# A change to a kernel

A Trainium2 kernel in raw Bass. Each change is traced through the code before it is run; then its result is given, and at the end why.

## The inputs

From the reference program:

~~~python
D_MODEL = 1024
BATCH = 1
SEQ = 1024
DEPTH = 1
HEAD_DIM = 64
D_MIX = D_MODEL
D_CONV = D_MIX // 2
D_ATTN = D_MIX - D_CONV
N_HEADS = D_ATTN // HEAD_DIM
CONV_WIDTH = 3
DILATED_BRANCHES = ((128, 1), (512, 4), (2048, 16))
BLOCK = 128
D_FF = ((-(-8 * D_MODEL // 3) + 255) // 256) * 256
D_IN = 3 * D_CONV + 3 * D_ATTN
EPS = 1e-6
N_META = 16
GRID_W = 64
Q_BLOCK = 128
A_HEADS = 8
A_HEAD_DIM = 64
A_QK_WIDTH = A_HEADS * 2 * A_HEAD_DIM
A_V_WIDTH = A_HEADS * 2 * A_HEAD_DIM
B_HEADS = 8
B_KV_HEADS = 2
B_GROUP = B_HEADS // B_KV_HEADS
B_HEAD_DIM = 128
B_Q_WIDTH = B_HEADS * B_HEAD_DIM
B_KV_WIDTH = B_KV_HEADS * B_HEAD_DIM
ROPE_THETA = 10000.0
SPLITS = (A_QK_WIDTH, A_QK_WIDTH, A_V_WIDTH, B_Q_WIDTH, B_KV_WIDTH, B_KV_WIDTH, D_MODEL, D_MODEL)
IN_WIDTH = sum(SPLITS)
N_EXPERTS = 16
EXPERT_FF = 512
CAPACITY_FACTOR = 2
_drawn_inputs = setup_inputs
def setup_inputs(seed=0):
    out = dict(first_inputs(seed))
    for name, value in second_inputs(seed + 1).items():
        if name != "x":
            out[name + "_2"] = value
    return out
def setup_inputs(seed=0):
    import zlib
    import numpy as np
    out = dict(_drawn_inputs(seed))
    spreads = {}
    factors = {'g_mix_2': 4.924,
     'lambda_q1_2': 8.0,
     'lambda_k1_2': 4.605,
     'lambda_q2_2': 4.027,
     'lambda_k2_2': 3.119,
     'g_subln_2': 8.0,
     'g_qnorm_2': 8.0,
     'g_knorm_2': 8.0,
     'g_ffn_2': 5.292}
    for name, (base, spread) in spreads.items():
        noise = np.random.default_rng([zlib.crc32(name.encode()), seed]).standard_normal(out[name].shape)
        drawn = base * np.exp(spread * noise) if base else spread * noise
        out[name] = __import__('jax').numpy.asarray(drawn.astype(out[name].dtype))
    for name, factor in factors.items():
        out[name] = (out[name] * factor).astype(out[name].dtype)
    return out
~~~

## The kernel

This version passes the check below. Parts that the changes do not touch are left out, as marked.

~~~python
from contextlib import ExitStack
import concourse.bass as bass
import numpy as np
from concourse import mybir
F32 = mybir.dt.float32
F32R = mybir.dt.float32r
U32 = mybir.dt.uint32
ALU = mybir.AluOpType
ACT = mybir.ActivationFunctionType
AX = mybir.AxisListType.X
P = 128
D = 1024
KD = D // P
T1 = 1024
META = 16
T2 = T1 + META
CH = 348
TP = 3 * CH
NT = T1 // P
BANK = 512
# ... lines 21 to 23 left out
HD = 64
# ... lines 25 to 35 left out
HB = 128
NE = 16
# ... lines 38 to 45 left out
CREDIT = 1
# ... lines 47 to 52 left out
def host_constants():
# ... lines 54 to 57 left out
    for half in (0, 64):
# ... lines 59 to 67 left out
    half = HB // 2
# ... lines 69 to 78 left out
def build(nc, A, out):
    ctx = ExitStack()
    with ctx:
# ... lines 82 to 86 left out
        def put(name, shape, dt=F32):
            t = at(name, shape, base[0], dt)
            base[0] += -(-size(shape) // 32) * 32
            return t
        class Overlay:
            def __init__(self, start, end):
                self.at, self.end = start, end
            def put(self, name, shape, dt=F32):
                t = at(name, shape, self.at, dt)
                self.at += -(-size(shape) // 32) * 32
                assert self.at <= self.end, (name, self.at, self.end)
                return t
        def sem(name):
            return ctx.enter_context(nc.semaphore(name))
# ... lines 101 to 111 left out
        small = put("small_sb", [P, 64])
# ... lines 113 to 119 left out
        norm0 = base[0]
# ... lines 121 to 124 left out
        xT_at = base[0]
# ... lines 126 to 131 left out
        o = Overlay(scratch, yT_at)
        x_in = o.put("x_in", [P, NT, D])
        meta_in = o.put("meta_in", [META, D])
        o = Overlay(xT_at, yT_at)
# ... lines 136 to 150 left out
        hid = at("hid", [P, NF, T1], xT_at)
        assert xT_at + 4 * NF * T1 <= yT_at
        hid_hi = [at(f"hid_hi{j}", [P, T1], uT_at + j * 8192, F32R) for j in range(4)]
        hid_lo = [at(f"hid_lo{j}", [P, T1], uT_at + j * 8192 + 4096, F32R) for j in range(4)]
        silu1 = sq
        x2T = at("x2T", [P, KD, TP], yT_at)
        oaT = at("oaT", [P, HEADS, TP], xT_at)
        o = Overlay(scratch, top)
        o_tok = o.put("o_tok", [P, NT + 1, D])
# ... lines 160 to 172 stand in the diff
        q_grp = o.put("q_grp", [P, GROUP, T2])
        swapped = o.put("swapped", [P, T2])
        cos = o.put("cos_sb", [P, T2])
        sin = o.put("sin_sb", [P, T2])
        kTb = o.put("kTb", [P, T2])
        Vb = o.put("Vb", [P, NT + 1, HB])
        qs = o.put("qs", [P, T2])
        EB = [o.put(f"EB{j}", [P, T2]) for j in range(2)]
        PTb = [o.put(f"PTb{j}", [P, NT + 1, P]) for j in range(2)]
        o = Overlay(ob_end, top)
        mergedT = o.put("mergedT", [P, KD, TP])
        h_row = [at(f"h_row{j}", [P, D], ring0 + j * 4096) for j in range(2)]
        u_row = [at(f"u_row{j}", [P, D], ring0 + 8192 + j * 4096) for j in range(2)]
        o = Overlay(scratch, top)
# ... lines 187 to 195 left out
        router = o.put("router_sb", [P, KD, NE])
        aff = o.put("aff", [P, NT + 1, NE])
        affT = o.put("affT", [NE, T2])
        best = o.put("best", [NE, 8 * ROUNDS])
        where = o.put("where", [NE, 8 * ROUNDS], U32)
        where_f = o.put("where_f", [NE, 8 * ROUNDS])
        pick = [o.put("pick_a", [P, NE], U32), o.put("pick_b", [REST, NE], U32)]
        pick_g = [o.put("pick_g_a", [P, 1], U32), o.put("pick_g_b", [REST, 1], U32)]
        pick_s = [o.put("pick_s_a", [P, 1], U32), o.put("pick_s_b", [REST, 1], U32)]
        weight = [o.put("weight_a", [P, NE]), o.put("weight_b", [REST, NE])]
        fin = [at(f"fin{j}", [P, D], xT_at + j * 4096) for j in range(NT)]
# ... lines 207 to 209 left out
        PS = ctx.enter_context(nc.psum_tensor("PS", [P, 8, BANK], F32))
        def bank(b, n=BANK, start=0, rows=P):
            return PS[0:rows, b, start:start + n]
        def banks(b, n, width):
            return PS[:, b:b + n, 0:width]
        def wide(b, n, rows=P):
            return PS[0:rows, :, :].rearrange("p b n -> p (b n)")[:, b * BANK:b * BANK + n]
        def thirds(t):
            return t.rearrange("p (n w) -> p n w", w=CH)
        x_keep = nc.dram_tensor("x_keep", (P, KD, TP), F32, kind="Internal").ap()
        h_rows = nc.dram_tensor("h_rows", (T2, D), F32, kind="Internal").ap()
        u_rows = nc.dram_tensor("u_rows", (T2, D), F32, kind="Internal").ap()
        def cols(w, tile):
            return w[bass.ds(tile, 1)].rearrange("a p c n -> p (a c) n")
        lasting = """seen eye_ld const_ld gain_ld lam_ld eps_set pad_set gain_set lam_dot lam_exp lam_done dist_ld keep_st keep_ld as_init""".split()
        first_block = """meta_ld bias_ld x_t x_act x_dve w_ld0 w_ld1 w_rounded w_split w_used n_hi n_lo
# ... lines 226 to 235 stand in the diff
        first_sems = {n: nc.alloc_semaphore(name=n) for n in first_block}
        S.update(first_sems)
        ring_ld = [sem(f"ring_ld{j}") for j in range(6)]
        xin_lds = [sem(f"xin_ld{j}") for j in range(NT)]
        N = {s: sem(f"norm_{s}") for s in ("sq", "acc", "ss", "sd", "r", "h")}
        def load(sp, j, src):
            sp.dma_start(ring[j][:, :, :], src).then_inc(ring_ld[j], 16)
        def norm_root(act, k, width, src, n_banks, w):
# ... lines 244 to 248 left out
            act.activation(sd[:, 0:width].rearrange("p (n w) -> p n w", w=w), banks(0, n_banks, w), ACT.Sqrt,
                           scale=1.0 / D, bias=eps[:, :]).then_inc(N["sd"], 1)
        def norm_total(dve, k, width):
            for c in range(KD):
# ... lines 253 to 255 left out
                else:
                    dve.wait_ge(N["acc"], k * KD + c)
                    dve.tensor_tensor(acc[:, 0:width], acc[:, 0:width], sq[c % 2][:, 0:width], ALU.add).then_inc(N["acc"], 1)
            dve.wait_ge(N["sd"], k + 1)
            dve.reciprocal(rs[:, 0:width], sd[:, 0:width]).then_inc(N["r"], 1)
            dve.wait_ge(N["r"], k + 1)
        def normed(dve, k, dst, src, c, width):
            return dve.scalar_tensor_tensor(dst, src[:, c, 0:width], gains[:, NORM_GAINS[k] + c:NORM_GAINS[k] + c + 1], rs[:, 0:width],
                                            ALU.mult, ALU.mult)
# ... lines 265 to 268 left out
        def norm_split(dve, k, src):
            norm_total(dve, k, T1)
            for c in range(KD + 1):
# ... lines 272 to 275 left out
                if c:
                    dve.wait_ge(S["n_hi"], k * KD + c)
                    dve.tensor_tensor(u_lo[:, c - 1, :], tmp[(c - 1) % 2][:, :], u_hi[:, c - 1, :], ALU.subtract).then_inc(S["n_lo"], 1)
        def norm_round(act, k):
            for c in range(KD):
                act.wait_ge(N["h"], k * KD + c + 1)
                act.activation(u_hi[:, c, :], tmp[c % 2][:, :], ACT.Copy).then_inc(S["n_hi"], 1)
        def seen(engine):
            engine.sem_inc(S["seen"], 1)
        mm = nc.tensor.matmul
# ... lines 286 to 329 left out
        with nc.Block() as block:
# ... lines 331 to 370 left out
            def _(act):
# ... lines 372 to 388 left out
                with act.Fori(0, DCT) as p:
# ... lines 390 to 406 left out
                    def exp(u):
                        nk = (u // 2 + 1) * P
                        act.wait_ge(S["a1_max"], 2 * NS * p + 2 * last_chunk[u // 2] + u % 2 + 1)
                        if u >= 4:
                            act.wait_ge(S["a1_rd"], 16 * p + u - 3)
                        act.activation(E1[u % 4][:, 0:nk], E1[u % 4][:, 0:nk], ACT.Exp, scale=-1.0, bias=small[:, u % 4:u % 4 + 1],
                                       accum_out=small[:, 4 + u % 4:5 + u % 4]).then_inc(S["a1_e"], 1)
# ... lines 414 to 473 left out
            def _(dve):
# ... lines 475 to 493 left out
                with dve.Fori(0, DCT) as p:
                    k0 = p * 3 + 1
# ... lines 496 to 521 left out
                    def scores(s):
                        t, kc = chunks[s]
                        k0, k1 = kc * BANK, min((kc + 1) * BANK, (t + 1) * P)
                        for a in range(2):
                            u = 2 * t + a
                            part, low = small[:, 20 + u % 4:21 + u % 4], small[:, u % 4:u % 4 + 1]
# ... lines 528 to 536 left out
                    def result(u):
                        dve.wait_ge(S["a1_e"], 16 * p + u + 1)
                        dve.reciprocal(small[:, 16 + u % 4:17 + u % 4], small[:, 4 + u % 4:5 + u % 4]).then_inc(S["a1_rd"], 1)
                        dve.wait_ge(S["a1_rd"], 16 * p + u + 1)
                        dve.wait_ge(S["a1_o"], NU * p + last_turn[u] + 1)
                        dve.tensor_scalar(y_tok[:, u // 2, bass.ds(p * P + (u % 2) * HD, HD)], bank(7, HD), small[:, 16 + u % 4:17 + u % 4],
                                          None, ALU.mult).then_inc(S["a1_y"], 1)
# ... lines 544 to 628 left out
            def _(pe):
# ... lines 630 to 649 left out
                with pe.Fori(0, DCT) as p:
# ... lines 651 to 672 left out
                    def scores(s):
                        t, kc = chunks[s]
                        k0, k1 = kc * BANK, min((kc + 1) * BANK, (t + 1) * P)
# ... lines 676 to 776 left out
        with nc.Block() as block:
            @block.sync
            def _(sp):
# ... lines 780 to 835 left out
                for t in range(NT + 1):
                    rows = P if t < NT else META
                    r0 = META + t * P if t < NT else 0
                    sp.wait_ge(S["hr_c"], 2 * (t + 1))
                    sp.dma_start(h_rows[r0:r0 + rows, :], h_row[t % 2][0:rows, :]).then_inc(row_st[t % 2], 16)
                    sp.wait_ge(S["ur_c"], 2 * (t + 1))
# ... lines 842 to 851 left out
                sp.wait_ge(S["ur_t"], 2 * (NT + 1))
                sp.dma_start(g_fin[:, :], A["g_final_2"].rearrange("(a n) -> a n", a=1).broadcast_to([P, D])).then_inc(S["gfin_ld"], 16)
                sp.wait_ge(S["ex_add_a"], 16 * NE)
                sp.wait_ge(S["ex_add_b"], 16 * NE)
# ... lines 856 to 862 left out
            def _(pool):
                pool.wait_ge(S["dist_ld"], 16)
                with pool.Fori(0, HEADS) as h:
                    pool.wait_ge(S["aa_max"], h * (2 * NT + 2) + CREDIT)
                    seen(pool)
                    pool.tensor_scalar(biasH[:, :], biasH[:, :], 0.5, None, ALU.mult).then_inc(S["aa_bias"], 1)
                for g in range(KV):
                    with pool.Fori(0, GROUP) as j:
# ... lines 871 to 873 left out
                        pool.tensor_copy(qs[:, :], q_grp[:, bass.ds(j, 1), :].rearrange("p a n -> p (a n)")).then_inc(S["bb_qs"], 1)
# ... lines 875 to 878 left out
                def gather(e):
                    for r in range(2):
                        pool.tensor_copy(pick_g[r][:, :], pick[r][:, bass.ds(e, 1)]).then_inc(S["ex_pick_g"], 1)
                    pool.wait_ge(S["ex_pick_g"], e * 2 + 2)
                    seen(pool)
                    for r, done in enumerate(("ex_xa", "ex_xb")):
                        pool.indirect_dma_start(xs[r][:, :], None, u_rows, bass.IndirectOffsetOnAxis(ap=pick_g[r][:, :], axis=0)).then_inc(S[done], 16)
                def scatter(e):
                    for r in range(2):
                        pool.tensor_copy(pick_s[r][:, :], pick[r][:, bass.ds(e, 1)]).then_inc(S["ex_pick_s"], 1)
                    pool.wait_ge(S["ex_pick_s"], e * 2 + 2)
                    for r, (rows, done) in enumerate((("ex_ra", "ex_add_a"), ("ex_rb", "ex_add_b"))):
                        pool.wait_ge(S[rows], e * 2 + 2 + CREDIT)
                        seen(pool)
                        pool.indirect_dma_start(h_rows, bass.IndirectOffsetOnAxis(ap=pick_s[r][:, :], axis=0), y_row[r][:, :], None,
                                                compute_op=ALU.add).then_inc(S[done], 16)
# ... lines 895 to 898 left out
                with pool.Fori(0, NE - 1) as e:
                    pool.wait_ge(S["ex_xt"], e * 3 + 3)
                    gather(e + 1)
                    scatter(e)
                scatter(NE - 1)
            @block.scalar
            def _(act):
                act.wait_ge(S["as_init"], 1)
# ... lines 907 to 913 stand in the diff
                    act.wait_ge(S["aa_v"], 3 * h + 3)
                    act.activation(Va[0:META, NT, :], bank(0, P, 0, META), ACT.Copy).then_inc(S["aa_vs"], 1)
                    def take_pt(t):
                        m = P if t < NT else META
                        act.wait_ge(S["aa_t"], 9 * h + t + 1)
                        if t >= 2:
                            act.wait_ge(S["aa_o"], 9 * h + t - 1)
                        act.activation(PTa[t % 2][:, 0:NT, 0:m], wide(5, NT * P).rearrange("p (j n) -> p j n", n=P)[:, :, 0:m], ACT.Copy).then_inc(S["aa_pt"], 1)
                        act.activation(PTa[t % 2][0:META, NT, 0:m], bank(7, m, 256, META), ACT.Copy).then_inc(S["aa_pt9"], 1)
                    def square(t):
                        m = P if t < NT else META
                        act.wait_ge(S["aa_y"], 9 * h + t + 1 + CREDIT)
# ... lines 926 to 944 stand in the diff
                for t in range(NT + 1):
                    m = P if t < NT else META
                    act.wait_ge(S["as_t"], 2 * t + 1)
                    act.activation(oaT[:, 0:4, t * P:t * P + m], bank(4 * (t % 2)).rearrange("p (c n) -> p c n", n=P)[:, :, 0:m], ACT.Copy,
                                   scale=g_heads[:, G_SUBI:G_SUBI + 1]).then_inc(S["as_o"], 1)
                    act.wait_ge(S["as_t"], 2 * t + 2)
                    act.activation(oaT[:, 4:8, t * P:t * P + m], bank(4 * (t % 2) + 1).rearrange("p (c n) -> p c n", n=P)[:, :, 0:m], ACT.Copy,
                                   scale=g_heads[:, G_SUBI:G_SUBI + 1]).then_inc(S["as_o"], 1)
                for g in range(KV):
                    v0, z0 = 3 * g, g * (GROUP + 1)
                    for n in range(2):
                        act.wait_ge(S["ob_v"], v0 + n + 1)
                        act.activation(Vb[:, 4 * n:4 * n + 4, :], bank(6 + n).rearrange("p (t n) -> p t n", n=P), ACT.Copy).then_inc(S["ob_vs"], 1)
                    act.wait_ge(S["ob_v"], v0 + 3)
                    act.activation(Vb[0:META, NT, :], bank(5, P, 0, META), ACT.Copy).then_inc(S["ob_vs"], 1)
                    def raw(n):
# ... lines 961 to 967 left out
                        act.activation(thirds(acc[:, :]), banks(3 * (n % 2), 3, CH), ACT.Copy, scale=gain).then_inc(S["ob_raw"], 1)
                        act.activation(thirds(sq[0][:, :]), banks(3 * (n % 2), 3, CH), ACT.Square).then_inc(S["ob_sq"], 1)
                    def root(n):
# ... lines 971 to 974 left out
                        act.activation(sd[:, 0:T1], wide(6, T1), ACT.Sqrt, scale=1.0 / HB, bias=eps[:, :]).then_inc(S["ob_sd"], 1)
                        act.activation(sd[:, T1:T2], bank(3 * (n % 2) + 2, META, 384), ACT.Sqrt, scale=1.0 / HB, bias=eps[:, :]).then_inc(S["ob_sd"], 1)
# ... lines 977 to 979 left out
                    with act.Fori(0, GROUP) as j:
                        def head(j):
                            return (g * GROUP + j) * 9
                        def take_pt(t):
# ... lines 984 to 987 left out
                            act.activation(PTb[t % 2][:, 0:NT, 0:m], wide(5, NT * P).rearrange("p (j n) -> p j n", n=P)[:, :, 0:m], ACT.Copy).then_inc(S["bb_pt"], 1)
                            act.activation(PTb[t % 2][0:META, NT, 0:m], bank(7, m, 256, META), ACT.Copy).then_inc(S["bb_pt9"], 1)
                        for t in range(NT + 1):
                            m = P if t < NT else META
                            act.wait_ge(S["bb_max"], head(j) + t + 1)
                            act.activation(EB[t % 2][0:m, :], EB[t % 2][0:m, :], ACT.Exp, scale=-1.0, bias=small[0:m, 24 + t % 2:25 + t % 2],
                                           accum_out=small[0:m, 26 + t % 2:27 + t % 2]).then_inc(S["bb_e"], 1)
                            if t >= 1:
                                take_pt(t - 1)
                        take_pt(NT)
                with act.Fori(0, KD) as d:
                    for k, (z, done, used) in enumerate((("mg_ga", "mg_sa", "mg_ma"), ("mg_gb", "mg_sb", "mg_mb"))):
                        act.wait_ge(S[z], d + 1)
                        act.wait_ge(S[used], d + CREDIT)
# ... lines 1002 to 1008 stand in the diff
                    for buf, first, src, done, st in ((h_row, 6, "hr_t", "hr_c", 0), (u_row, 2, "ur_t", "ur_c", 2)):
                        if t >= 2:
                            act.wait_ge(row_st[st + t % 2], 16 * (t // 2))
                        for n in range(2):
                            act.wait_ge(S[src], 2 * t + n + 1)
                            act.activation(buf[t % 2][0:rows, n * BANK:(n + 1) * BANK], bank(first + n, BANK, 0, rows), ACT.Copy).then_inc(S[done], 1)
                act.sem_inc(S["ex_rb"], CREDIT)
                with act.Fori(0, NE) as e:
# ... lines 1017 to 1021 left out
                    for n in range(2):
                        act.wait_ge(S["ex_r"], e * 2 + n + 1)
                        seen(act)
                        act.activation(y_row[1][:, n * BANK:(n + 1) * BANK], bank(5 + n, BANK, 0, REST), ACT.Copy,
                                       scale=weight[1][:, bass.ds(e, 1)]).then_inc(S["ex_rb"], 1)
                for t in range(NT):
                    act.wait_ge(xin_lds[t], 32)
                    act.activation(fin_sq[:, :], fin[t][:, :], ACT.Square, accum_out=fin_s[:, 0, t:t + 1]).then_inc(S["fin_q"], 1)
                    act.wait_ge(S["fin_q"], t + 1)
                    act.activation(fin_s[:, 1, t:t + 1], fin_s[:, 0, t:t + 1], ACT.Sqrt, scale=1.0 / D, bias=eps[:, :]).then_inc(S["fin_sd"], 1)
            @block.vector
            def _(dve):
                for n in ("aa_max", "aa_y", "mg_ma", "mg_mb", "ex_ra"):
                    dve.sem_inc(S[n], CREDIT)
                for n in ("ex_h", "w2_x"):
                    dve.sem_inc(S[n], 2 * CREDIT)
                dve.wait_ge(S["keep_st"], 48)
# ... lines 1039 to 1061 stand in the diff
                            dve.tensor_tensor_reduce(e[0:m, T1:T2], bank(4, META, META * k, m), zero[0:m, :].broadcast_to([m, META]), -1.0, part,
                                                     ALU.add, ALU.min, low).then_inc(S["aa_max"], 1)
                    def combine(t):
# ... lines 1065 to 1070 stand in the diff
                        dve.wait_ge(S["aa_sm"], 27 * h + 3 * t + 2)
# ... lines 1072 to 1088 stand in the diff
                for t in range(NT + 1):
                    m = P if t < NT else META
                    o3 = o_tok[0:m, t, :].rearrange("p (h n) -> p h n", n=P)
                    dve.tensor_tensor(o3, o3, ss2[0:m, t, :].unsqueeze(2).broadcast_to([m, HEADS, P]), ALU.mult).then_inc(S["as_n"], 1)
                dve.wait_ge(S["rope_ld"], 32)
                for g in range(KV):
                    z0 = g * (GROUP + 1)
                    for n in range(GROUP + 1):
# ... lines 1097 to 1103 left out
                        dve.tensor_tensor(sq[1][:, 0:T2], acc[:, 0:T2], cos[:, :], ALU.mult).then_inc(S["ob_m"], 1)
                        dve.wait_ge(S["ob_sd"], 2 * i + 2)
                        dve.reciprocal(rs[:, 0:T2], sd[:, 0:T2]).then_inc(S["ob_r"], 1)
                        dve.wait_ge(S["ob_sw"], i + 1)
                        for k in range(3):
                            w = min(CH, T2 - k * CH)
                            c = slice(k * CH, k * CH + w)
                            if i and k == 0:
                                dve.wait_ge(S["ob_m3"], i)
                            ins = dve.tensor_tensor(swapped[:, c], bank(3 * (n % 2) + k, w), sin[:, c], ALU.mult)
# ... lines 1114 to 1116 left out
                        dve.tensor_tensor(swapped[:, :], swapped[:, :], sq[1][:, 0:T2], ALU.add).then_inc(S["ob_m3"], 1)
                        dve.wait_ge(S["ob_m3"], i + 1)
                        dve.wait_ge(S["ob_r"], i + 1)
                        dve.tensor_tensor(dst, swapped[:, :], rs[:, 0:T2], ALU.mult).then_inc(S["ob_q"], 1)
                    with dve.Fori(0, GROUP) as j:
                        def head(j):
                            return (g * GROUP + j) * 9
                        def scores(t):
                            m = P if t < NT else META
                            e = EB[t % 2]
                            part, low = small[0:m, 28 + t % 2:29 + t % 2], small[0:m, 24 + t % 2:25 + t % 2]
# ... lines 1128 to 1131 left out
                            dve.tensor_tensor_reduce(e[0:m, 0:T1], wide(2 * (t % 2), T1, m), zero[0:m, :].broadcast_to([m, T1]), -1.0, BIG, ALU.add, ALU.min,
                                                     part).then_inc(S["bb_part"], 1)
                            dve.wait_ge(S["bb_part"], head(j) + t + 1)
                            seen(dve)
                            dve.tensor_tensor_reduce(e[0:m, T1:T2], bank(4, META, META * (t % 2), m), zero[0:m, :].broadcast_to([m, META]), -1.0, part,
                                                     ALU.add, ALU.min, low).then_inc(S["bb_max"], 1)
                        def divide(t):
# ... lines 1139 to 1141 left out
                            dve.reciprocal(r, small[0:m, 26 + t % 2:27 + t % 2]).then_inc(S["bb_rd"], 1)
                            dve.wait_ge(S["bb_rd"], head(j) + t + 1)
                            dve.tensor_scalar(EB[t % 2][0:m, :], EB[t % 2][0:m, :], r, None, ALU.mult).then_inc(S["bb_p"], 1)
                        def result(t):
                            m = P if t < NT else META
                            dve.wait_ge(S["bb_o"], head(j) + t + 1)
                            dve.tensor_copy(obT[:, bass.ds(g * GROUP + j, 1), t * P:t * P + m].rearrange("p a n -> p (a n)"), bank(7, m)).then_inc(S["bb_ob"], 1)
                        for t in range(NT + 1):
                            scores(t)
                            if t >= 2:
                                result(t - 2)
                            divide(t)
                        result(NT - 1)
                        result(NT)
                dve.memset(oaT[:, :, T2:TP], 0.0).then_inc(S["pad_set"], 1)
                dve.memset(obT[:, :, T2:TP], 0.0).then_inc(S["pad_set"], 1)
                with dve.Fori(0, KD) as d:
                    m = mergedT[:, bass.ds(d, 1), :].rearrange("p a (n w) -> p (a n) w", w=CH)
                    dve.wait_ge(S["mg_sa"], d + 1)
                    dve.wait_ge(S["mg_ya"], d + 1)
                    dve.tensor_tensor(m, thirds(sq[0][:, :]), banks(3, 3, CH), ALU.mult).then_inc(S["mg_ma"], 1)
                    dve.wait_ge(S["mg_sb"], d + 1)
                    dve.wait_ge(S["mg_yb"], d + 1)
                    dve.tensor_tensor(thirds(acc[:, :]), thirds(sq[1][:, :]), banks(3, 3, CH), ALU.mult).then_inc(S["mg_mb"], 1)
                    dve.wait_ge(S["mg_mb"], d + 1 + CREDIT)
                    dve.wait_ge(S["mg_ma"], d + 1 + CREDIT)
                    dve.tensor_tensor(m, m, thirds(acc[:, :]), ALU.add).then_inc(S["mg_tmp"], 1)
                dve.wait_ge(S["keep_ld"], 48)
                with dve.Fori(0, KD // 2) as i:
                    for j in range(2):
                        dve.wait_ge(S["w2_z"], 2 * i + j + 1)
# ... lines 1173 to 1200 stand in the diff
                    dve.wait_ge(S["tk_max"], r + 1)
                    dve.max_index(where[:, e8], best[:, e8], affT[:, :]).then_inc(S["tk_idx"], 1)
                    if r < ROUNDS - 1:
                        dve.wait_ge(S["tk_idx"], r + 1)
                        dve.match_replace(affT[:, :], best[:, e8], affT[:, :], -1.0).then_inc(S["tk_rep"], 1)
                        dve.wait_ge(S["tk_rep"], r + 1)
                dve.wait_ge(S["tk_idx"], ROUNDS)
                dve.tensor_copy(where_f[:, :], where[:, :]).then_inc(S["tk_f"], 1)
                dve.wait_ge(S["tk_t"], 1)
                for r, rows in enumerate((P, REST)):
                    dve.tensor_copy(pick[r][:, :], bank(0, NE, 2 * r * NE, rows)).then_inc(S["tk_c"], 1)
                    dve.tensor_copy(weight[r][:, :], bank(0, NE, (2 * r + 1) * NE, rows)).then_inc(S["tk_c"], 1)
                dve.wait_ge(S["tk_c"], 4)
                with dve.Fori(0, NE) as e:
# ... lines 1215 to 1217 left out
                    for j in range(EK):
                        dve.wait_ge(S["ex_s"], e * EK + j + 1)
                        dve.wait_ge(S["ex_u"], e * EK + j + 1)
                        dve.tensor_tensor(hidT[:, j, :], silu_e[j % 2][:, :], bank(4 + 2 * (j % 2), CAP), ALU.mult).then_inc(S["ex_h"], 1)
# ... lines 1222 to 1225 left out
                    for n in range(2):
                        dve.wait_ge(S["ex_r"], e * 2 + n + 1)
                        dve.tensor_scalar(y_row[0][:, n * BANK:(n + 1) * BANK], bank(3 + n), weight[0][:, bass.ds(e, 1)], None, ALU.mult).then_inc(S["ex_ra"], 1)
                dve.wait_ge(S["gfin_ld"], 16)
                for t in range(NT):
                    dve.wait_ge(S["fin_sd"], t + 1)
                    dve.reciprocal(fin_s[:, 2, t:t + 1], fin_s[:, 1, t:t + 1]).then_inc(S["fin_r"], 1)
                    dve.wait_ge(S["fin_r"], t + 1)
                    dve.scalar_tensor_tensor(fin[t][:, :], fin[t][:, :], fin_s[:, 2, t:t + 1], g_fin[:, :], ALU.mult, ALU.mult).then_inc(S["fin_o"], 1)
            @block.tensor
            def _(pe):
# ... lines 1237 to 1239 left out
                with pe.Fori(0, HEADS) as h:
                    pe.wait_ge(ring_ld[0], 16 * h + 16 * before[0] + 16)
                    project(ring[0], uT, 0, 3, CH).then_inc(S["aa_q"], 1)
                    pe.wait_ge(ring_ld[1], 16 * h + 16 * before[1] + 16)
                    project(ring[1], uT, 3, 3, CH).then_inc(S["aa_k"], 1)
                    pe.wait_ge(ring_ld[2], 16 * h + 16 * before[2] + 16)
                    for n in range(3):
                        if n == 1:
# ... lines 1248 to 1253 stand in the diff
                                last = mm(bank(6 + n if n < 2 else 0, P, (t % 4) * P, m), uT[:, c, t * P:t * P + m], ring[2][:, c, :],
                                          start=(c == 0), stop=(c == KD - 1))
                        last.then_inc(S["aa_v"], 1)
# ... lines 1257 to 1274 stand in the diff
                        pe.wait_ge(S["aa_c"], 9 * h + t + 1)
                        if m < P:
                            seen(pe)
                        for j in range(NT):
                            turn(bank(5 + j // 4, m, (j % 4) * P), e[0:m, j * P:(j + 1) * P], m)
                        if t >= 1:
                            pe.wait_ge(S["aa_y"], 9 * h + t + CREDIT)
                            if m < P:
                                seen(pe)
                        turn(bank(7, m, 256, META), e[0:m, T1:T2], m).then_inc(S["aa_t"], 1)
                    def values(t):
                        m = P if t < NT else META
                        pe.wait_ge(S["aa_pt"], 9 * h + t + 1)
                        pe.wait_ge(S["aa_pt9"], 9 * h + t + 1)
                        for j in range(NT):
                            mm(bank(7, P, 0, m), PTa[t % 2][:, j, 0:m], Va[:, j, :], start=(j == 0), stop=False)
                        mm(bank(7, P, 0, m), PTa[t % 2][0:META, NT, 0:m], Va[0:META, NT, :], start=False, stop=True).then_inc(S["aa_o"], 1)
# ... lines 1292 to 1299 left out
                for t in range(NT + 1):
                    m = P if t < NT else META
                    pe.wait_ge(S["as_n"], t + 1)
                    for half in range(2):
                        if t >= 2:
                            pe.wait_ge(S["as_o"], 2 * (t - 2) + half + 1)
# ... lines 1306 to 1310 left out
                for g in range(KV):
# ... lines 1312 to 1322 left out
                    def normed(n):
# ... lines 1324 to 1332 left out
                        mm(bank(first + 2, META, 384), ones[:, :], sq[0][:, T1:T2], start=True, stop=True).then_inc(S["ob_ss"], 1)
# ... lines 1334 to 1338 left out
                    for n in range(GROUP + 1):
# ... lines 1340 to 1348 left out
                        project(ring[5 if n else 4], uT, 3 * (n % 2), 3, CH).then_inc(S["ob_z"], 1)
# ... lines 1350 to 1352 left out
                    with pe.Fori(0, GROUP) as j:
                        def head(j):
                            return (g * GROUP + j) * 9
                        def scores(t):
# ... lines 1357 to 1366 left out
                            mm(bank(4, META, META * (t % 2), m), qs[:, t * P:t * P + m], kTb[:, T1:T2], start=True, stop=True).then_inc(S["bb_s"], 1)
                        def turn_probs(t):
# ... lines 1369 to 1378 left out
                            turn(bank(7, m, 256, META), EB[t % 2][0:m, T1:T2], m).then_inc(S["bb_t"], 1)
                        def values(t):
# ... lines 1381 to 1385 left out
                            mm(bank(7, m), Vb[0:META, NT, :], PTb[t % 2][0:META, NT, 0:m], start=False, stop=True).then_inc(S["bb_o"], 1)
# ... lines 1387 to 1397 left out
                with pe.Fori(0, KD) as d:
                    for k, (src, z, first, free) in enumerate(((uT, "mg_ga", 0, None), (oaT, "mg_ya", 3, "mg_mb"), (uT, "mg_gb", 0, "mg_sa"), (obT, "mg_yb", 3, "mg_ma"))):
# ... lines 1400 to 1408 left out
                        project(ring[k], src, first, 3, CH).then_inc(S[z], 1)
                before = [KV, KV * GROUP]
                pe.wait_ge(S["mg_tmp"], KD)
                with pe.Fori(0, KD // 2) as i:
                    for j in range(2):
                        pe.wait_ge(ring_ld[4 + j], 16 * i + 16 * before[j] + 16)
                        pe.wait_ge(S["w2_x"], 2 * i + j - 1 + 2 * CREDIT)
                        project(ring[4 + j], mergedT, 3 * j, 3, CH).then_inc(S["w2_z"], 1)
                norm_sum(pe, 3, 3, CH)
                pe.wait_ge(S["router_ld"], 16)
                pe.wait_ge(N["h"], 4 * KD)
                for t in range(NT + 1):
                    m = P if t < NT else META
                    for c in range(KD):
                        last = mm(bank(0, NE, t * NE, m), uT[:, c, t * P:t * P + m], router[:, c, :], start=(c == 0), stop=(c == KD - 1))
                last.then_inc(S["lg_z"], 1)
                def rows(t):
                    m = P if t < NT else META
                    for src, first, done, free in ((xT, 6, "hr_t", "hr_c"), (uT, 2, "ur_t", "ur_c")):
                        for n in range(2):
                            if t:
                                pe.wait_ge(S[free], 2 * (t - 1) + n + 1)
                            for c in range(4):
                                last = turn(bank(first + n, P, c * P, m), src[:, 4 * n + c, t * P:t * P + m])
# ... lines 1433 to 1439 stand in the diff
                    if t in (3, 7, 8):
                        last.then_inc(S["lg_t"], 1)
                for t in range(3, NT + 1):
                    rows(t)
                pe.wait_ge(S["tk_f"], 1)
                for r, (c, n) in enumerate(((0, P), (P, REST))):
                    for k, src in enumerate((where_f, best)):
                        last = turn(bank(0, NE, (2 * r + k) * NE, n), src[:, c:c + n], NE)
                last.then_inc(S["tk_t"], 1)
                pe.wait_ge(S["tk_c"], 4)
                pe.wait_ge(S["ur_c"], 2 * (NT + 1))
                pe.wait_ge(S["hr_c"], 2 * (NT + 1))
                with pe.Fori(0, NE) as e:
# ... lines 1453 to 1523 left out
~~~

## The check

Each version is built for the chip and then run in the instruction-level simulator with its race detector on. The run must end, and the outputs must be finite and agree with the reference within bounds. A version can fail by a data race, a semaphore race, a deadlock, NaN or inf, wrong values, a read of memory that it has not written, or a refusal by the build. The simulator fills memory that was never written with NaN and refuses most reads of bytes that still belong to an earlier tile. The race detector takes semaphore waits and drains, with what follows from them, as order. Queue order serves between TensorE's matmuls and transposes, except in the row-tile case below; on another engine it does not order a compute instruction's write after an earlier compute instruction's read, whatever the distance. It also counts as data races, when nothing orders them, two engines on one PSUM bank and 32-partition quadrant, reads included; two matmuls from different row tiles of one tiling mode into one bank and quadrant; and two Pool instructions in which different Q7 cores both read or both write the same 16 partitions, the cores being counted from each operand's start partition. A wait on an engine's compute instruction covers its earlier compute instructions. Most reads of SBUF or PSUM bytes last written under another tensor's name are refused, padding included.

## Change 1, to the kernel above

~~~diff
--- before.py
+++ after.py
@@ -160,13 +160,16 @@
         biasH = o.put("biasH", [P, 2 * T1 - P])
         kmeta = o.put("kmeta", [P, 2 * META])
         qTa = o.put("qTa", [P, TP])
-        kTa = o.put("kTa", [P, TP])
+        q_parts = [o.put(f"q_parts{k}", [P, TP], F32R) for k in range(2)]
         Va = o.put("Va", [P, NT + 1, P])
         EA = [[o.put(f"EA{j}{m}", [P, T2]) for m in range(2)] for j in range(2)]
         PTa = [o.put(f"PTa{j}", [P, NT + 1, P]) for j in range(2)]
         ss2 = at("ss2", [P, NT + 1, HEADS], norm0)
         junk = at("junk", [P, P], norm0 + 512)
         rs2 = at("rs2", [P, NT + 1, HEADS], norm0 + 1024 + 512)
+        o = Overlay(norm0 + 2048, xT_at)
+        k_lead = [o.put(f"k_lead{k}", [P, TP], F32R) for k in range(2)]
+        k_rest = [o.put(f"k_rest{k}", [P, TP], F32R) for k in range(2)]
         o = Overlay(scratch, top)
         obT = o.put("obT", [P, HEADS, TP])
         ob_end = o.at
@@ -226,10 +229,10 @@
             conv_u conv_a conv_k conv_y mix_sq mix_acc cn_sum cn_sd cn_r cn_n cn_hi cn_lo
             a1_sq a1_ss a1_sd a1_r a1_qn a1_vf a1_vt a1_vs a1_s a1_max a1_e a1_t a1_pt_d a1_pt_a a1_o a1_y a1_rd
             a1_ysq a1_ysd a1_yr a1_yn a1_yt a1_hi a1_lo wo_x up_s up_h hid_hi hid_lo dn_z dn_x""".split()
-        second_block = """aa_bias aa_q aa_k aa_v aa_qs aa_ks aa_vs aa_s aa_part aa_max aa_e aa_sm aa_c aa_t aa_pt aa_pt9 aa_o aa_y aa_ssq as_sd
+        second_block = """aa_bias aa_q aa_k aa_v aa_qs aa_qh aa_ql aa_kh aa_ks aa_vs aa_s aa_part aa_max aa_e aa_sm aa_c aa_t aa_pt aa_pt9 aa_o aa_y aa_ssq as_sd
             as_r as_n as_t as_o ob_v ob_vs ob_z ob_raw ob_sq ob_ss ob_sd ob_r ob_sw ob_m ob_m2 ob_m3 ob_q rope_ld bb_qs bb_s bb_part
             bb_max bb_e bb_rd bb_p bb_t bb_pt bb_pt9 bb_o bb_ob mg_ga mg_ya mg_gb mg_yb mg_sa mg_sb mg_ma mg_mb mg_tmp w2_z w2_x
-            router_ld lg_z lg_set lg_c lg_max lg_sub lg_e lg_sum lg_r lg_aff lg_t lg_tc hr_t hr_c ur_t ur_c tk_max tk_idx
+            router_ld lg_z router_step    lg_e    lg_t  hr_t hr_c ur_t ur_c tk_max tk_idx
             tk_rep tk_f tk_t tk_c ex_pick_g ex_pick_s ex_xa ex_xb ex_xt ex_xc ex_g ex_u ex_s ex_h ex_y ex_yt ex_r ex_ra ex_rb
             ex_add_a ex_add_b ex_free gfin_ld fin_q fin_sd fin_r fin_o fin_st""".split()
         S = {n: sem(n) for n in lasting}
@@ -907,7 +910,14 @@
                 act.wait_ge(S["keep_st"], 48)
                 with act.Fori(0, HEADS) as h:
                     act.wait_ge(S["aa_q"], h + 1)
+                    for k in range(2):
+                        half = slice(k * HD, (k + 1) * HD)
+                        act.activation(thirds(q_parts[k][half, :]), PS[half, 0:3, 0:CH], ACT.Copy, scale=HD ** -0.5).then_inc(S["aa_qh"], 1)
                     act.activation(thirds(qTa[:, :]), banks(0, 3, CH), ACT.Copy, scale=HD ** -0.5).then_inc(S["aa_qs"], 1)
+                    act.wait_ge(S["aa_k"], h + 1)
+                    for k in range(2):
+                        for n in range(2):
+                            act.activation(thirds(k_lead[k][n * HD:(n + 1) * HD, :]), PS[k * HD:(k + 1) * HD, 3:6, 0:CH], ACT.Copy).then_inc(S["aa_kh"], 1)
                     for n in range(2):
                         act.wait_ge(S["aa_v"], 3 * h + n + 1)
                         act.activation(Va[:, 4 * n:4 * n + 4, :], bank(6 + n).rearrange("p (t n) -> p t n", n=P), ACT.Copy).then_inc(S["aa_vs"], 1)
@@ -926,19 +936,31 @@
                         act.activation(junk[0:m, :], o_tok[0:m, t, bass.ds(h * P, P)], ACT.Square,
                                        accum_out=ss2[0:m, t, bass.ds(h, 1)]).then_inc(S["aa_ssq"], 1)
                         act.wait_ge(S["aa_ssq"], 9 * h + t + 1)
+                    def exp(t, k):
+                        m = P if t < NT else META
+                        act.wait_ge(S["aa_max"], 18 * h + 2 * t + k + 1 + CREDIT)
+                        e = EA[t % 2][k]
+                        act.activation(e[0:m, :], e[0:m, :], ACT.Exp, scale=-1.0, bias=small[0:m, 8 + 2 * (t % 2) + k:9 + 2 * (t % 2) + k],
+                                       accum_out=small[0:m, 12 + 2 * (t % 2) + k:13 + 2 * (t % 2) + k]).then_inc(S["aa_e"], 1)
+                    def result(t):
+                        m = P if t < NT else META
+                        act.wait_ge(S["aa_o"], 9 * h + t + 1)
+                        seen(act)
+                        act.activation(o_tok[0:m, t, bass.ds(h * P, P)], bank(7, P, 0, m), ACT.Copy, scale=small[0:m, 20 + t % 3:21 + t % 3]).then_inc(S["aa_y"], 1)
                     for t in range(NT + 1):
-                        m = P if t < NT else META
-                        for k in range(2):
-                            act.wait_ge(S["aa_max"], 18 * h + 2 * t + k + 1 + CREDIT)
-                            e = EA[t % 2][k]
-                            act.activation(e[0:m, :], e[0:m, :], ACT.Exp, scale=-1.0, bias=small[0:m, 8 + 2 * (t % 2) + k:9 + 2 * (t % 2) + k],
-                                           accum_out=small[0:m, 12 + 2 * (t % 2) + k:13 + 2 * (t % 2) + k]).then_inc(S["aa_e"], 1)
+                        exp(t, 0)
+                        if t >= 2:
+                            result(t - 2)
+                        exp(t, 1)
                         if t >= 1:
                             take_pt(t - 1)
                         if t >= 3:
                             square(t - 3)
+                    result(NT - 1)
                     take_pt(NT)
-                    for t in range(NT - 2, NT + 1):
+                    square(NT - 2)
+                    result(NT)
+                    for t in range(NT - 1, NT + 1):
                         square(t)
                 act.wait_ge(S["aa_ssq"], 9 * HEADS)
                 act.activation(rs2[:, :, :], ss2[:, :, :], ACT.Sqrt, scale=1.0 / P, bias=eps[:, :]).then_inc(S["as_sd"], 1)
@@ -1002,7 +1024,7 @@
                         act.activation(thirds(sq[k][:, :]), banks(0, 3, CH), ACT.Sigmoid).then_inc(S[done], 1)
                 act.wait_ge(S["w2_x"], KD + 2 * CREDIT)
                 norm_root(act, 3, TP, xT, 3, CH)
-                act.wait_ge(S["lg_sub"], 1)
+                act.wait_ge(S["router_step"], 5)
                 act.activation(aff[:, :, :], aff[:, :, :], ACT.Exp).then_inc(S["lg_e"], 1)
                 for t in range(NT + 1):
                     rows = P if t < NT else META
@@ -1039,23 +1061,32 @@
                 dve.memset(kmeta[:, :], 0.0).then_inc(S["as_init"], 1)
                 dve.wait_ge(S["as_init"], 2)
                 with dve.Fori(0, HEADS) as h:
+                    for k in range(2):
+                        half, other = slice(k * HD, (k + 1) * HD), slice((1 - k) * HD, (2 - k) * HD)
+                        dve.wait_ge(S["aa_qh"], 2 * h + k + 1)
+                        dve.scalar_tensor_tensor(thirds(q_parts[k][other, :]), PS[half, 0:3, 0:CH], HD ** -0.5, thirds(q_parts[k][half, :]),
+                                                 ALU.mult, ALU.subtract).then_inc(S["aa_ql"], 1)
                     dve.wait_ge(S["aa_k"], h + 1)
-                    dve.tensor_copy(thirds(kTa[:, :]), banks(3, 3, CH)).then_inc(S["aa_ks"], 1)
+                    for k in range(2):
+                        for n in range(2):
+                            half = slice(k * HD, (k + 1) * HD)
+                            dve.wait_ge(S["aa_kh"], 4 * h + 2 * k + n + 1)
+                            dve.tensor_tensor(thirds(k_rest[k][n * HD:(n + 1) * HD, :]), PS[half, 3:6, 0:CH], thirds(k_lead[k][half, :]), ALU.subtract).then_inc(S["aa_ks"], 1)
                     for k in range(2):
                         half = slice(k * HD, (k + 1) * HD)
                         dve.tensor_copy(kmeta[half, k * META:(k + 1) * META], PS[half, 5, T1 - 2 * CH:T2 - 2 * CH]).then_inc(S["aa_ks"], 1)
                     dve.wait_ge(S["aa_bias"], h + 1)
                     def scores(t):
                         m = P if t < NT else META
-                        dve.wait_ge(S["aa_s"], 9 * h + t + 1)
-                        if t >= 2:
-                            dve.wait_ge(S["aa_t"], 9 * h + t - 1)
-                        seen(dve)
                         for k in range(2):
                             e = EA[t % 2][k]
                             low = small[0:m, 8 + 2 * (t % 2) + k:9 + 2 * (t % 2) + k]
                             part = small[0:m, 16 + k:17 + k]
                             bias = biasH[:, T1 - P - t * P:2 * T1 - P - t * P] if t < NT else zero[0:m, :].broadcast_to([m, T1])
+                            dve.wait_ge(S["aa_s"], 18 * h + 2 * t + k + 1)
+                            if t >= 2 and k == 0:
+                                dve.wait_ge(S["aa_t"], 9 * h + t - 1)
+                            seen(dve)
                             dve.tensor_tensor_reduce(e[0:m, 0:T1], wide(2 * k, T1, m), bias, -1.0, BIG, ALU.add, ALU.min, part).then_inc(S["aa_part"], 1)
                             dve.wait_ge(S["aa_part"], 18 * h + 2 * t + k + 1)
                             seen(dve)
@@ -1065,6 +1096,8 @@
                         m = P if t < NT else META
                         den = [small[0:m, 12 + 2 * (t % 2) + k:13 + 2 * (t % 2) + k] for k in range(2)]
                         r2, c2, r1 = small[0:m, 40 + t % 2:41 + t % 2], small[0:m, 42 + t % 2:43 + t % 2], small[0:m, 20 + t % 3:21 + t % 3]
+                        if t >= 3:
+                            dve.wait_ge(S["aa_y"], 9 * h + t - 2 + CREDIT)
                         dve.wait_ge(S["aa_e"], 18 * h + 2 * t + 2)
                         dve.reciprocal(r2, den[1]).then_inc(S["aa_sm"], 1)
                         dve.reciprocal(r1, den[0]).then_inc(S["aa_sm"], 1)
@@ -1072,17 +1105,9 @@
                         dve.tensor_scalar(c2, den[0], r2, lam_sm[0:m, 4:5], ALU.mult, ALU.mult).then_inc(S["aa_sm"], 1)
                         dve.wait_ge(S["aa_sm"], 27 * h + 3 * t + 3)
                         dve.scalar_tensor_tensor(EA[t % 2][0][0:m, :], EA[t % 2][1][0:m, :], c2, EA[t % 2][0][0:m, :], ALU.mult, ALU.add).then_inc(S["aa_c"], 1)
-                    def result(t):
-                        m = P if t < NT else META
-                        dve.wait_ge(S["aa_o"], 9 * h + t + 1)
-                        dve.tensor_scalar(o_tok[0:m, t, bass.ds(h * P, P)], bank(7, P, 0, m), small[0:m, 20 + t % 3:21 + t % 3], None, ALU.mult).then_inc(S["aa_y"], 1)
                     for t in range(NT + 1):
                         scores(t)
-                        if t >= 2:
-                            result(t - 2)
                         combine(t)
-                    result(NT - 1)
-                    result(NT)
                 dve.wait_ge(S["as_sd"], 1)
                 dve.reciprocal(ss2[:, :, :], rs2[:, :, :]).then_inc(S["as_r"], 1)
                 dve.wait_ge(S["as_r"], 1)
@@ -1173,28 +1198,28 @@
                         residual(dve, 2 * i + j, 3 * j, 3, CH, "w2_x", None)
                 dve.wait_ge(S["w2_x"], KD + 2 * CREDIT)
                 norm_apply(dve, 3, TP, xT, uT)
-                dve.memset(aff[:, :, :], 0.0).then_inc(S["lg_set"], 1)
-                dve.wait_ge(S["lg_set"], 1)
+                dve.memset(aff[:, :, :], 0.0).then_inc(S["router_step"], 1)
+                dve.wait_ge(S["router_step"], 1)
                 dve.wait_ge(S["lg_z"], 1)
-                dve.tensor_copy(aff[:, 0:NT, :], bank(0, NT * NE).rearrange("p (t n) -> p t n", n=NE)).then_inc(S["lg_c"], 1)
-                dve.tensor_copy(aff[0:META, NT, :], bank(0, NE, NT * NE, META)).then_inc(S["lg_c"], 1)
-                dve.wait_ge(S["lg_c"], 2)
+                dve.tensor_copy(aff[:, 0:NT, :], bank(0, NT * NE).rearrange("p (t n) -> p t n", n=NE)).then_inc(S["router_step"], 1)
+                dve.tensor_copy(aff[0:META, NT, :], bank(0, NE, NT * NE, META)).then_inc(S["router_step"], 1)
+                dve.wait_ge(S["router_step"], 3)
                 row_max, row_sum = small[:, 32:32 + NT + 1], small[:, 48:48 + NT + 1]
-                dve.tensor_reduce(row_max, aff[:, :, :], AX, ALU.max).then_inc(S["lg_max"], 1)
-                dve.wait_ge(S["lg_max"], 1)
-                dve.tensor_tensor(aff[:, :, :], aff[:, :, :], row_max.unsqueeze(2).broadcast_to([P, NT + 1, NE]), ALU.subtract).then_inc(S["lg_sub"], 1)
+                dve.tensor_reduce(row_max, aff[:, :, :], AX, ALU.max).then_inc(S["router_step"], 1)
+                dve.wait_ge(S["router_step"], 4)
+                dve.tensor_tensor(aff[:, :, :], aff[:, :, :], row_max.unsqueeze(2).broadcast_to([P, NT + 1, NE]), ALU.subtract).then_inc(S["router_step"], 1)
                 dve.wait_ge(S["lg_e"], 1)
-                dve.tensor_reduce(row_sum, aff[:, :, :], AX, ALU.add).then_inc(S["lg_sum"], 1)
-                dve.wait_ge(S["lg_sum"], 1)
-                dve.reciprocal(row_max, row_sum).then_inc(S["lg_r"], 1)
-                dve.wait_ge(S["lg_r"], 1)
-                dve.tensor_tensor(aff[:, :, :], aff[:, :, :], row_max.unsqueeze(2).broadcast_to([P, NT + 1, NE]), ALU.mult).then_inc(S["lg_aff"], 1)
+                dve.tensor_reduce(row_sum, aff[:, :, :], AX, ALU.add).then_inc(S["router_step"], 1)
+                dve.wait_ge(S["router_step"], 6)
+                dve.reciprocal(row_max, row_sum).then_inc(S["router_step"], 1)
+                dve.wait_ge(S["router_step"], 7)
+                dve.tensor_tensor(aff[:, :, :], aff[:, :, :], row_max.unsqueeze(2).broadcast_to([P, NT + 1, NE]), ALU.mult).then_inc(S["router_step"], 1)
                 for n in range(2):
                     dve.wait_ge(S["lg_t"], n + 1)
-                    dve.tensor_copy(affT[:, META + n * BANK:META + (n + 1) * BANK], bank(n, BANK, 0, NE)).then_inc(S["lg_tc"], 1)
+                    dve.tensor_copy(affT[:, META + n * BANK:META + (n + 1) * BANK], bank(n, BANK, 0, NE)).then_inc(S["router_step"], 1)
                 dve.wait_ge(S["lg_t"], 3)
-                dve.tensor_copy(affT[:, 0:META], bank(4, META, 0, NE)).then_inc(S["lg_tc"], 1)
-                dve.wait_ge(S["lg_tc"], 3)
+                dve.tensor_copy(affT[:, 0:META], bank(4, META, 0, NE)).then_inc(S["router_step"], 1)
+                dve.wait_ge(S["router_step"], 11)
                 for r in range(ROUNDS):
                     e8 = slice(8 * r, 8 * r + 8)
                     dve.max(best[:, e8], affT[:, :]).then_inc(S["tk_max"], 1)
@@ -1248,6 +1273,7 @@
                             pe.wait_ge(S["aa_y"], 9 * h + CREDIT)
                         if n == 2:
                             pe.wait_ge(S["aa_qs"], h + 1)
+                            pe.wait_ge(S["aa_ql"], 2 * h + 2)
                         for t in range(4 * n, min(4 * n + 4, NT + 1)):
                             m = P if t < NT else META
                             for c in range(KD):
@@ -1257,18 +1283,22 @@
                     def scores(t):
                         m = P if t < NT else META
                         if t == 0:
-                            pe.wait_ge(S["aa_ks"], 3 * h + 3)
+                            pe.wait_ge(S["aa_ks"], 6 * h + 6)
                             pe.wait_ge(S["aa_vs"], 3 * h + 3)
-                        else:
-                            pe.wait_ge(S["aa_max"], 18 * h + 2 * t + CREDIT)
-                        if m < P:
-                            seen(pe)
-                        for k0 in (0, BANK):
-                            for a in range(2):
-                                r = slice(a * HD, (a + 1) * HD)
-                                mm(bank(2 * a + k0 // BANK, BANK, 0, m), qTa[r, t * P:t * P + m], kTa[r, k0:k0 + BANK], start=True, stop=True)
-                        last = mm(bank(4, 2 * META, 0, m), qTa[:, t * P:t * P + m], kmeta[:, :], start=True, stop=True)
-                        last.then_inc(S["aa_s"], 1)
+                        for k in range(2):
+                            if t:
+                                pe.wait_ge(S["aa_part"], 18 * h + 2 * t + k - 1)
+                            for keys, part in ((0, k_lead), (1, k_rest)):
+                                for b in range(2):
+                                    last = mm(bank(2 * k + b, BANK, 0, m), q_parts[k][:, t * P:t * P + m], part[k][:, b * BANK:(b + 1) * BANK],
+                                              start=(keys == 0), stop=(keys == 1))
+                            if k == 0:
+                                if t:
+                                    pe.wait_ge(S["aa_max"], 18 * h + 2 * t + CREDIT)
+                                if m < P:
+                                    seen(pe)
+                                last = mm(bank(4, 2 * META, 0, m), qTa[:, t * P:t * P + m], kmeta[:, :], start=True, stop=True)
+                            last.then_inc(S["aa_s"], 1)
                     def turn_probs(t):
                         m = P if t < NT else META
                         e = EA[t % 2][0]
@@ -1433,7 +1463,7 @@
                             last.then_inc(S[done], 1)
                 for t in range(3):
                     rows(t)
-                pe.wait_ge(S["lg_aff"], 1)
+                pe.wait_ge(S["router_step"], 8)
                 for t in range(NT + 1):
                     m = P if t < NT else META
                     last = turn(bank(t // 4 if t < NT else 4, m, (t % 4) * P, NE), aff[0:m, t, :], m)
~~~

### Trace

1. The diff, hunk by hunk.
 - Overlays: `kTa` goes and `q_parts` (two [128,1044] F32R) arrives. `k_lead` and `k_rest` (four of the same) lie in `norm0+2048..xT_at`.
 - Names: `aa_qh aa_ql aa_kh` are new, and nine `lg_*` router semaphores become `router_step`.
 - ACT head prologue: reads banks 0-2 by halves into `q_parts`, then whole into `qTa`. It reads banks 3-5 four times into `k_lead`.
 - ACT loop: `exp` is split out, and `result` moves here from DVE with `scale=` from `small`.
 - ACT router: waits for `router_step` 5.
 - DVE prologue: writes the low halves of `q_parts` and four `k_rest` halves. `scores` waits per k on `aa_s`.
 - DVE `combine`: a new `aa_y` wait, with `result` removed.
 - DVE router: one counter reaching 11.
 - PE: an added `aa_ql` wait, `aa_ks` at 6h+6, four f32r matmuls per k, and `aa_s` twice per t. `turn` of `aff` waits for `router_step` 8.

2. Space. One [128,1044] 4-byte tile takes 4176 bytes, padded to 4192. Four take 16768. `ss2`, `junk` and `rs2` end at norm0+1536+288 = 1824, below 2048. `Overlay.put` asserts the end against `xT_at`. The size of the norm area is in omitted lines, so the sum cannot be formed in full. If it holds the five TP-wide buffers `sq[0]`, `sq[1]`, `acc`, `sd` and `rs`, it has 20960 bytes, against 18816 needed.

3. Router counter. memset gives 1, the copies 3, the maximum 4, the subtraction 5. ACT waits for 5 and gives `lg_e`. The sum gives 6, the reciprocal 7, the product 8. PE waits for 8. Two copies plus one give 11. Only DVE increments, and its waits for 1, 3, 4, 6, 7 and 11 match. The two copies give 2 and 3, and the wait is for both. No mismatch here.

4. PE `scores`. Do the split waits protect the banks? For t=1, k=0, `aa_part` must reach 18h+1: the k=0 read of banks 0-1 at t=0 is done. For k=1 it must reach 18h+2: banks 2-3 are read. Bank 4 waits for `aa_max` 18h+2+CREDIT, both small reads at t=0. At t=8 the numbers are 18h+15, 18h+16 and 18h+16+CREDIT. DVE waits for `aa_s` 18h+2t+k+1, matching two increments per t. Each bank gets start on `k_lead` and stop on `k_rest`, with different banks interleaved only. That holds.

5. Algebra. `q_parts[0]` has the high part in rows 0-63 and the low part in 64-127; `q_parts[1]` has them swapped. `k_lead[k]` has the same rounded key in both halves, and `k_rest[k]` its remainder in both. The contraction over 128 rows gives (hi+lo)·lead + (hi+lo)·rest. The values would be right once every operand has landed.

6. The moved `result`. ACT waits for `aa_o` 9h+t+1 before reading bank 7, and the scale r1 was written before `aa_c` and so before that `aa_o`. Slot `20 + t % 3` is rewritten at t=3 after `aa_y` 9h+1+CREDIT, which is result(0). `square(t)` waits for `aa_y` 9h+t+1+CREDIT. At the tail result(7) precedes square(6) and result(8) precedes square(7). ACT's wait inside iteration t needs values(t-2), whose `aa_pt` came in iteration t-1. The PE loop order is left out, so no cycle can be shown.

7. ACT and DVE on banks 0-2, h=0. ACT issues qh(k=0) reading `PS[0:64, 0:3, 0:CH]`, qh(k=1) reading rows 64-127, then `qTa` from `banks(0, 3, CH)` on all rows. DVE waits `dve.wait_ge(S["aa_qh"], 2 * h + k + 1)`, so at 1 it starts reading `PS[half, 0:3, 0:CH]` on rows 0-63. Is that read ordered with the `qTa` read? ACT has no `aa_ql` wait, and its next wait is `aa_k`. DVE does not wait for `aa_qs` either; only PE waits for `aa_qs` and `aa_ql`, later. With k=1 DVE starts at `aa_qh` 2, exactly when ACT begins the full `qTa` read. Both engines are on banks 0-2 in quadrants 2 and 3 with nothing between them. The Trainium skill's PSUM page says that two different engines on one bank and 32-partition quadrant collide, a ScalarE read against a VectorE read included. This is followed to a failure: an unordered PSUM conflict.

8. Banks 3-5, h=0. ACT makes four reads: rows 0-63 twice, then rows 64-127 twice. DVE starts its first `k_rest` operation at `aa_kh` 1, reading `PS[half, 3:6, 0:CH]` on rows 0-63, while ACT's second copy may read the same rows. The same conflict arises again. For k=1, n=0 the wait is `aa_kh` 3 and in0 is rows 64-127 while ACT's fourth copy reads them too.

9. `k_lead` operand. For k=1, n=0 DVE reads `thirds(k_lead[k][half, :])` with half = 64:128. That half is written by ACT's k=1, n=1 copy, which is increment 4h+4. The wait is `4 * h + 2 * k + n + 1` = 4h+3. So DVE reads bytes whose write is not awaited: an SBUF data race. At h=0 these bytes hold earlier norm data under another name, so on some schedules it would also show as a stale or refused read. For k=0 the read half is 0:64, written at increment 4h+1, and the waits cover it.

10. Operand rules. `scalar_tensor_tensor` has one PSUM input and one SBUF input, starting on the same quadrant. The output on the other half is a legal start (0 or 64). The f32r tiles are all written as F32R by ACT or DVE before the matmuls, and both matmul operands are F32R. 512 columns fit a bank. Nothing here suggests a refusal.

11. Weighing. The conflict in step 7 comes first in program order and exists for every head. Steps 8 and 9 add more unordered pairs shortly after. The refused read of step 9 comes later than the first PSUM pair, though it could be what is reported if the detector misses reads against reads. The forecast is a data race, on the PSUM banks read by ACT and DVE at once and on `k_lead[1]`.

Verdict before the run: it fails with a data race (chance of passing: 3 in 100).

### Result

The version failed with a data race.

~~~text
PsumBankConflict: PSUM bank conflict (core 0): DVE READ(PS) and the earlier Activation READ(PS) both use PSUM bank 0, partitions 0-31, and nothing orders them: the earlier instruction is Activation instruction #298 and engine DVE is only synchronized with Activation instructions through #296.
Prior Instruction I-4047 : ACT Activation out=[dt.float32@qTa_116_set:[[1044, 128], [1, 1044]]] in=[dt.float32@PS_set:[[4096, 128], [512, 3], [1, 348]], 0, 0.125, 0] func=ActivationFunctionType.Copy  update:S[aa_qs]++1
Current Instruction I-4886 : DVE TensorScalarPtr wait:S[aa_qh]>=R[DVE_tmp_4883] out=[dt.float32r@q_parts0_117_set+66816:[[1044, 64], [1, 1044]]] in=[dt.float32@PS_set:[[4096, 64], [512, 3], [1, 348]], 0.125, dt.float32r@q_parts0_117_set:[[1044, 64], [1, 1044]]] op0=AluOpType.mult reverse0=False op1=AluOpType.subtract reverse1=False apply_transpose=False is_tensor_scalar_addr=False is_scalar_tensor_tensor=True is_tensor_tensor_scan=False negate_second_output=False  update:S[aa_ql]++1
~~~

## Trying a fix

Step 7 found this fault. ACT #298 (I-4047) is the `qTa` read of banks 0-2, while I-4886 is the `aa_ql` instruction released by `aa_qh`, covering ACT only through #296. Steps 8 and 9 hold for `aa_kh`, so both waits must cover ACT's final read.

~~~diff
--- before.py
+++ after.py
@@ -1064,5 +1064,5 @@
                     for k in range(2):
                         half, other = slice(k * HD, (k + 1) * HD), slice((1 - k) * HD, (2 - k) * HD)
-                        dve.wait_ge(S["aa_qh"], 2 * h + k + 1)
+                        dve.wait_ge(S["aa_qs"], h + 1)
                         dve.scalar_tensor_tensor(thirds(q_parts[k][other, :]), PS[half, 0:3, 0:CH], HD ** -0.5, thirds(q_parts[k][half, :]),
                                                  ALU.mult, ALU.subtract).then_inc(S["aa_ql"], 1)
@@ -1071,5 +1071,5 @@
                         for n in range(2):
                             half = slice(k * HD, (k + 1) * HD)
-                            dve.wait_ge(S["aa_kh"], 4 * h + 2 * k + n + 1)
+                            dve.wait_ge(S["aa_kh"], 4 * h + 4)
                             dve.tensor_tensor(thirds(k_rest[k][n * HD:(n + 1) * HD, :]), PS[half, 3:6, 0:CH], thirds(k_lead[k][half, :]), ALU.subtract).then_inc(S["aa_ks"], 1)
                     for k in range(2):
~~~

`aa_qs` at h+1 follows all three ACT reads of banks 0-2, and `aa_kh` at 4h+4 follows all four of banks 3-5, including the writes of both `k_lead[1]` halves. ACT needs nothing from DVE in between, so no cycle arises. PE already waits for `aa_ql` and `aa_ks` before reusing the banks. The remaining risk is a hidden fault in the left-out PE order, the overlay space or the moved `result`. Chance of passing: 82 in 100.

The patched version passed the check.

The pass confirms the missing order: `aa_qs` covers ACT's last read of banks 0-2, and `aa_kh` at 4h+4 its last of banks 3-5, though no chip run was made and neither hunk was tested alone. It cures the fault. For k=0 of `k_rest`, 4h+2 would do, so some overlap is given up. `aa_qh` is left without a printed waiter. ACT could instead wait for `aa_ql` before `qTa`.

## Why change 1 failed

The deciding rule, that two engines may not touch one bank and quadrant unordered, reads included, is stated by the check and by the Trainium skill's PSUM page. Before the change ACT alone read banks 0-2 in this prologue and DVE alone banks 3-5.

A chip would be harmed if the reads overlap: that page reports `PSUM_COLLISION` and mostly wrong data for colliding ScalarE and VectorE reads. The overlap is likely, since k=1's DVE operation becomes ready just as the full copy does; not run on a chip.

The trace in hindsight. The forecast was right. Step 7 decided it, though it dwells on k=1 and quadrants 2 and 3, while the run reported k=0 and partitions 0-31.

Step 1 is false in "nine `lg_*` router semaphores": eight go, namely `lg_set lg_c lg_max lg_sub lg_sum lg_r lg_aff lg_tc`.

Steps 8 and 9 named further faults that the failing run did not reach. Step 9's arithmetic holds: increment 4h+4 writes the half read after waiting for 4h+3. The patched version closes both by waiting for 4h+4.

Steps 2 and 6 rested partly on left-out lines; the pass settles their space and deadlock doubts for the simulator.

To carry over. When an operation that reads PSUM is split so that ScalarE makes a rounded part and VectorE the remainder, check each engine's later accesses, reads included, to the same bank and quadrant too, since a wait on the first copy does not cover the copies issued after it. Make each wait count reach at least the increment of the copy that writes the half actually read.
